# Earlier starts for the first projection of each mixer and the first dense feed-forward product: weight splits interleaved with the norm evacuation, waits made finer, filler matmuls reduced

A Trainium2 kernel in raw Bass, reviewed for correctness before it was run.

## The reference

~~~python
import math
import jax, jax.numpy as jnp
from jax import lax
import numpy as np
D_MODEL = 1024
BATCH = 1
SEQ = 256
DEPTH = 2
CHUNK = 64
HEAD_DIM = 64
RWKV_HEADS = 8
SB_HEADS = 8
RWKV_W = RWKV_HEADS * HEAD_DIM
SB_W = SB_HEADS * HEAD_DIM
D_MIX = RWKV_W + SB_W
DECAY_RANK = 32
ICLR_RANK = 32
VRES_RANK = 32
GATE_RANK = 96
D_FF = 3584
N_EXPERTS = 8
TOP_K = 2
SB_BLOCK = 128
NORM_EPS = 1e-6
LNX_EPS = 64e-5
DECAY_SCALE = math.exp(-0.5)
kernel_name = 'hybrid_rwkv7_stickbreaking_moe_block'
def _rwkv_cols(has_vres):
    return 3 * RWKV_W + DECAY_RANK + ICLR_RANK + GATE_RANK + (VRES_RANK if has_vres else 0)
def _rmsnorm(x, g):
    xf = x.astype(jnp.float32)
    y = xf * lax.rsqrt(jnp.mean(xf * xf, axis=-1, keepdims=True) + NORM_EPS)
    return (y * g.astype(jnp.float32)).astype(x.dtype)
def _heads(t, n_heads):
    return t.reshape(t.shape[:-1] + (n_heads, t.shape[-1] // n_heads))
def _token_shift(p, mu):
    prev = jnp.pad(p, ((0, 0), (1, 0), (0, 0)))[:, :-1]
    return p + mu * (prev - p)
def _rwkv7_scan(r, w, k, v, z, b):
    def step(S, inp):
        r_t, w_t, k_t, v_t, z_t, b_t = inp
        Sz = jnp.einsum('bhvk,bhk->bhv', S, z_t)
        S = S * w_t[:, :, None, :] + Sz[..., None] * b_t[:, :, None, :] + v_t[..., None] * k_t[:, :, None, :]
        return S, jnp.einsum('bhvk,bhk->bhv', S, r_t)
    B, T, H, N = r.shape
    xs = (jnp.moveaxis(r, 1, 0), jnp.moveaxis(w, 1, 0), jnp.moveaxis(k, 1, 0),
          jnp.moveaxis(v, 1, 0), jnp.moveaxis(z, 1, 0), jnp.moveaxis(b, 1, 0))
    _, ys = lax.scan(step, jnp.zeros((B, H, N, N), jnp.float32), xs)
    return jnp.moveaxis(ys, 0, 1)
def _rwkv7_group(proj, p, v_first):
    f32 = jnp.float32
    has_vres = v_first is not None
    sizes = [RWKV_W] * 3 + [DECAY_RANK, ICLR_RANK, GATE_RANK] + ([VRES_RANK] if has_vres else [])
    parts = jnp.split(_token_shift(proj, p['mu']), [int(o) for o in np.cumsum(sizes)[:-1]], axis=-1)
    r, k, v, w_dn, a_dn, g_dn = parts[:6]
    decay = jnp.exp(-DECAY_SCALE * jax.nn.sigmoid((p['decay0'] + jnp.tanh(w_dn) @ p['decay_up']).astype(f32)))
    iclr = jax.nn.sigmoid((p['iclr0'] + a_dn @ p['iclr_up']).astype(f32))
    gate = (jax.nn.sigmoid(g_dn) @ p['gate_up']).astype(f32)
    if has_vres:
        v = v + (v_first - v) * jax.nn.sigmoid(p['vres0'] + parts[6] @ p['vres_up'])
    else:
        v_first = v
    r, k, v = r.astype(f32), k.astype(f32), v.astype(f32)
    kk = _heads(k * p['k_k'], RWKV_HEADS)
    kk = kk * lax.rsqrt(jnp.maximum(jnp.sum(kk * kk, axis=-1, keepdims=True), 1e-12))
    k = k * (1.0 + (iclr - 1.0) * p['k_a'])
    rh, kh, vh = _heads(r, RWKV_HEADS), _heads(k, RWKV_HEADS), _heads(v, RWKV_HEADS)
    wh, ah = _heads(decay, RWKV_HEADS), _heads(iclr, RWKV_HEADS)
    y = _rwkv7_scan(rh, wh, kh, vh, -kk, kk * ah)
    mean = jnp.mean(y, axis=-1, keepdims=True)
    var = jnp.mean(jnp.square(y - mean), axis=-1, keepdims=True)
    y = ((y - mean) * lax.rsqrt(var + LNX_EPS)).reshape(r.shape) * p['lnx_g'] + p['lnx_b']
    bonus = (jnp.sum(rh * kh * p['r_k'], axis=-1, keepdims=True) * vh).reshape(r.shape)
    return (y + bonus) * gate, v_first
def _stick_breaking(q, k, v):
    B, T, H, N = q.shape
    f32 = jnp.float32
    qh = jnp.transpose(q, (0, 2, 1, 3)).astype(f32) * (N ** -0.5)
    kh = jnp.transpose(k, (0, 2, 1, 3)).astype(f32)
    vh = jnp.transpose(v, (0, 2, 1, 3)).astype(f32)
    nb = T // SB_BLOCK
    q_blocks = jnp.transpose(qh.reshape(B, H, nb, SB_BLOCK, N), (2, 0, 1, 3, 4))
    kpos = jnp.arange(T)
    def block(args):
        qb, i = args
        qpos = i * SB_BLOCK + jnp.arange(SB_BLOCK)
        z = jnp.einsum('bhqd,bhkd->bhqk', qb, kh)
        mask = kpos[None, :] < qpos[:, None]
        log_keep = jnp.where(mask, jax.nn.log_sigmoid(-z), 0.0)
        between = lax.cumsum(log_keep, axis=3, reverse=True) - log_keep
        att = jnp.where(mask, jnp.exp(jax.nn.log_sigmoid(z) + between), 0.0)
        return jnp.einsum('bhqk,bhkd->bhqd', att, vh)
    o = lax.map(block, (q_blocks, jnp.arange(nb)))
    return jnp.transpose(o, (1, 0, 3, 2, 4)).reshape(B, T, H, N)
def _mixer(h, p, v_first):
    proj = h @ p['w_in']
    n_rwkv = p['mu'].shape[0]
    y_a, v_first = _rwkv7_group(proj[..., :n_rwkv], p, v_first)
    q, k, v = jnp.split(proj[..., n_rwkv:], 3, axis=-1)
    o = _stick_breaking(_heads(q, SB_HEADS), _heads(k, SB_HEADS), _heads(v, SB_HEADS))
    o = o * lax.rsqrt(jnp.mean(o * o, axis=-1, keepdims=True) + NORM_EPS)
    y_b = o.reshape(h.shape[:-1] + (SB_W,)) * p['sb_g']
    y = jnp.concatenate([y_a, y_b], axis=-1).astype(h.dtype) @ p['w_out']
    return y, v_first
def _swiglu(h, w_gate, w_up, w_down):
    return (jax.nn.silu(h @ w_gate) * (h @ w_up)) @ w_down
def _moe(h, router, w_gate, w_up, w_down):
    B, T, D = h.shape
    hf = h.reshape(B * T, D)
    logits = (hf @ router).astype(jnp.float32)
    top_v, top_i = lax.top_k(logits, TOP_K)
    gates = jax.nn.softmax(top_v, axis=-1)
    dense_gate = jnp.sum(jax.nn.one_hot(top_i, N_EXPERTS, dtype=jnp.float32) * gates[..., None], axis=1)
    dense_gate = dense_gate.astype(h.dtype)
    out = jnp.zeros_like(hf)
    for e in range(N_EXPERTS):
        out = out + dense_gate[:, e:e + 1] * _swiglu(hf, w_gate[e], w_up[e], w_down[e])
    return out.reshape(B, T, D)
def _gain(key, n):
    return 1.0 + 0.05 * jax.random.normal(key, (n,), jnp.float32)
def _normal(key, shape, scale):
    return scale * jax.random.normal(key, shape, jnp.float32)
def _init_layer(key, l):
    ks = jax.random.split(key, 24)
    has_vres = l > 0
    n_rwkv = _rwkv_cols(has_vres)
    s = '_' + str(l)
    p = {}
    p['mix_pre' + s] = _gain(ks[0], D_MODEL)
    p['w_in' + s] = _normal(ks[1], (D_MODEL, n_rwkv + 3 * SB_W), D_MODEL ** -0.5)
    p['mu' + s] = jax.random.uniform(ks[2], (n_rwkv,), jnp.float32)
    p['decay0' + s] = _normal(ks[3], (RWKV_W,), 1.0)
    p['decay_up' + s] = _normal(ks[4], (DECAY_RANK, RWKV_W), DECAY_RANK ** -0.5)
    p['iclr0' + s] = _normal(ks[5], (RWKV_W,), 0.5)
    p['iclr_up' + s] = _normal(ks[6], (ICLR_RANK, RWKV_W), ICLR_RANK ** -0.5)
    p['gate_up' + s] = _normal(ks[7], (GATE_RANK, RWKV_W), GATE_RANK ** -0.5)
    if has_vres:
        p['vres0' + s] = _normal(ks[8], (RWKV_W,), 0.5)
        p['vres_up' + s] = _normal(ks[9], (VRES_RANK, RWKV_W), VRES_RANK ** -0.5)
    p['k_k' + s] = 0.85 + _normal(ks[10], (RWKV_W,), 0.05)
    p['k_a' + s] = 1.0 + _normal(ks[11], (RWKV_W,), 0.05)
    p['r_k' + s] = _normal(ks[12], (RWKV_HEADS, HEAD_DIM), 0.1)
    p['lnx_g' + s] = _gain(ks[13], RWKV_W)
    p['lnx_b' + s] = _normal(ks[14], (RWKV_W,), 0.02)
    p['sb_g' + s] = _gain(ks[15], SB_W)
    p['w_out' + s] = _normal(ks[16], (D_MIX, D_MODEL), D_MIX ** -0.5)
    p['mix_post' + s] = _gain(ks[17], D_MODEL)
    p['ffn_pre' + s] = _gain(ks[18], D_MODEL)
    if l % 2 == 0:
        p['ff_gate' + s] = _normal(ks[19], (D_MODEL, D_FF), D_MODEL ** -0.5)
        p['ff_up' + s] = _normal(ks[20], (D_MODEL, D_FF), D_MODEL ** -0.5)
        p['ff_down' + s] = _normal(ks[21], (D_FF, D_MODEL), D_FF ** -0.5)
    else:
        p['router' + s] = _normal(ks[19], (D_MODEL, N_EXPERTS), D_MODEL ** -0.5)
        p['moe_gate' + s] = _normal(ks[20], (N_EXPERTS, D_MODEL, D_FF), D_MODEL ** -0.5)
        p['moe_up' + s] = _normal(ks[21], (N_EXPERTS, D_MODEL, D_FF), D_MODEL ** -0.5)
        p['moe_down' + s] = _normal(ks[22], (N_EXPERTS, D_FF, D_MODEL), D_FF ** -0.5)
    p['ffn_post' + s] = _gain(ks[23], D_MODEL)
    return p
def setup_inputs(seed: int = 0) -> dict:
    key = jax.random.key(seed)
    ks = jax.random.split(key, DEPTH + 1)
    params = {'x': jax.random.normal(ks[0], (BATCH, SEQ, D_MODEL), jnp.float32)}
    for l in range(DEPTH):
        params.update(_init_layer(ks[l + 1], l))
    return params
def reference(x,
              mix_pre_0, w_in_0, mu_0, decay0_0, decay_up_0, iclr0_0, iclr_up_0, gate_up_0,
              k_k_0, k_a_0, r_k_0, lnx_g_0, lnx_b_0, sb_g_0, w_out_0, mix_post_0,
              ffn_pre_0, ff_gate_0, ff_up_0, ff_down_0, ffn_post_0,
              mix_pre_1, w_in_1, mu_1, decay0_1, decay_up_1, iclr0_1, iclr_up_1, gate_up_1,
              vres0_1, vres_up_1,
              k_k_1, k_a_1, r_k_1, lnx_g_1, lnx_b_1, sb_g_1, w_out_1, mix_post_1,
              ffn_pre_1, router_1, moe_gate_1, moe_up_1, moe_down_1, ffn_post_1):
    layers = [
        dict(mix_pre=mix_pre_0, w_in=w_in_0, mu=mu_0, decay0=decay0_0, decay_up=decay_up_0,
             iclr0=iclr0_0, iclr_up=iclr_up_0, gate_up=gate_up_0, k_k=k_k_0, k_a=k_a_0,
             r_k=r_k_0, lnx_g=lnx_g_0, lnx_b=lnx_b_0, sb_g=sb_g_0, w_out=w_out_0,
             mix_post=mix_post_0, ffn_pre=ffn_pre_0, ffn=(ff_gate_0, ff_up_0, ff_down_0),
             ffn_post=ffn_post_0),
        dict(mix_pre=mix_pre_1, w_in=w_in_1, mu=mu_1, decay0=decay0_1, decay_up=decay_up_1,
             iclr0=iclr0_1, iclr_up=iclr_up_1, gate_up=gate_up_1, vres0=vres0_1, vres_up=vres_up_1,
             k_k=k_k_1, k_a=k_a_1, r_k=r_k_1, lnx_g=lnx_g_1, lnx_b=lnx_b_1, sb_g=sb_g_1,
             w_out=w_out_1, mix_post=mix_post_1, ffn_pre=ffn_pre_1,
             ffn=(router_1, moe_gate_1, moe_up_1, moe_down_1), ffn_post=ffn_post_1),
    ]
    v_first = None
    for l in range(DEPTH):
        p = layers[l]
        y, v_first = _mixer(_rmsnorm(x, p['mix_pre']), p, v_first)
        x = x + _rmsnorm(y, p['mix_post'])
        hn = _rmsnorm(x, p['ffn_pre'])
        f = _swiglu(hn, *p['ffn']) if l % 2 == 0 else _moe(hn, *p['ffn'])
        x = x + _rmsnorm(f, p['ffn_post'])
    return x
_drawn_inputs = setup_inputs
def setup_inputs(seed=0):
    import zlib
    import numpy as np
    out = dict(_drawn_inputs(seed))
    spreads = {}
    factors = {}
    for name, (base, spread) in spreads.items():
        noise = np.random.default_rng([zlib.crc32(name.encode()), seed]).standard_normal(out[name].shape)
        drawn = base * np.exp(spread * noise) if base else spread * noise
        out[name] = __import__('jax').numpy.asarray(drawn.astype(out[name].dtype))
    for name, factor in factors.items():
        out[name] = (out[name] * factor).astype(out[name].dtype)
    return out
~~~

## The kernel before

This version passed the check below.

Parts that the change does not touch are left out, as marked.

~~~python
import math
from contextlib import ExitStack
import numpy as np
import concourse.bass as bass
import concourse.mybir as mybir
F32, F32R, I32 = mybir.dt.float32, mybir.dt.float32r, mybir.dt.int32
ALU, ACT, AX = mybir.AluOpType, mybir.ActivationFunctionType, mybir.AxisListType
P = 128
TOK, D, F = 256, 1024, 3584
TT = TOK // P
KD = D // P
HD = 64
RW = 512
G = RW // P
NSB = 8
LO_WA, LO_G = 64, 96
RANK = 32
NE, BIG, SMALL, EXTRA = 8, 96, 64, 6
SEL = BIG + SMALL
COLS, SMALL_AT, LAST_AT = 24, 12, 24
MAX_PAIRS = NE // 2 + EXTRA
FB = 512
NB = F // FB
FT = 256
NF = F // FT
NC = TOK // HD
MID = HD // 2 - 1
LEVELS = 6
DECAY_SCALE = math.exp(-0.5)
NORM_EPS, LNX_EPS = 1e-6, 64e-5
MASKED = -1e30
EXP_LN_TABLE = 6
ROW = dict(mu=0, decay0=14, iclr0=18, vres0=22, k_k=26, k_a=30, r_k=34, lnx_g=38, lnx_b=42, sb_g=46,
           mix_pre=50, ffn_pre=58)
NROWS = 66
LAYER_INPUTS = ["mix_pre", "w_in", "mu", "decay0", "decay_up", "iclr0", "iclr_up", "gate_up", "k_k",
                "k_a", "r_k", "lnx_g", "lnx_b", "sb_g", "w_out", "mix_post", "ffn_pre"]
INPUTS = (["x"] + [n + "_0" for n in LAYER_INPUTS + ["ff_gate", "ff_up", "ff_down", "ffn_post"]]
          + [n + "_1" for n in LAYER_INPUTS + ["vres0", "vres_up", "router", "moe_gate", "moe_up",
                                               "moe_down", "ffn_post"]])
SIGNALS = """x_loaded params_loaded prepared cols_mm cols_ready coef_ready ups_zero ups_loaded
# ... lines 42 to 60 left out
class Stream:
    def __init__(self, s, part, token_tiles, slot0, credit):
        self.T, self.slot0, self.credit = token_tiles, slot0, credit
        self.gu_loaded = [s[part + "gu_loaded0"], s[part + "gu_loaded1"]]
# ... lines 65 to 76 left out
def build(nc, a, out):
    with ExitStack() as ctx:
        s = {n: ctx.enter_context(nc.semaphore(n)) for n in SIGNALS}
        mw_loaded = [s[f"mw_loaded{i}"] for i in range(4)]
        bank = [ctx.enter_context(nc.psum_tensor(f"bank{i}", [P, 512], F32)) for i in range(8)]
# ... lines 82 to 201 left out
        def post_tmp(m, t, half):
            return scr[:, t, half] if m in (0, 2) else xn_half(t, half)
        ff = Stream(s, "ff_", 2, 1, 0)
        def each_pair(eng, step):
            step(0, False, True)
# ... lines 207 to 213 left out
        FIRST_BIG_BANKS = (3, 4)
        def first_big(j):
            return bank[FIRST_BIG_BANKS[j]][:, 0:4 * BIG].rearrange("p (k n) -> p k n", n=BIG)
        SCATTER_BANKS, LAST_BANKS, LAST_SEL_BANK = (2, 7, 3, 4), (2, 0, 3, 4), 1
        def merge_no(l, level, r):
            return (l * (LEVELS - 1) + level - 1) * 2 + r
        halves = [slice(i * HD, (i + 1) * HD) for i in range(2)]
        def chunk(c):
            return slice(c * HD, (c + 1) * HD)
        def head(h):
            return slice(h * HD, (h + 1) * HD)
        def pair_of_heads(g):
            return slice(g * P, (g + 1) * P)
        def square(of, r, hh, q):
            return of[:, r, hh, q]
        def inverse(r, hh, q):
            return ddT[:, r, hh, 0, q]
        def inverse_t(r, hh, q):
            return ddT[:, r, hh, 1, q]
        NORM_BUSY, ROUTE_BUSY, MERGE_BUSY = (18, 21, 22, 11, 3, 13), (19, 4), (8, 6)
        block = ctx.enter_context(nc.Block())
        PIECES = 13
        PRODUCED = (2, 4, 6, 8, 10, 12, 14, 16, 18, 20, 22, 23, 25)
        PROJ = PRODUCED[-1]
        def piece_width(l, p):
            return width(l) - 3 * RW if p == 6 else FT
        def piece_at(l, p):
            return p * FT if p <= 6 else width(l) + (p - 7) * FT
        def piece_slot(l, p):
            return (p + 2 * l) % 4
        def piece_load(l, p):
            return sum(piece_slot(m, q) == piece_slot(l, p) for m in range(l + 1) for q in range(PIECES)
                       if (m, q) <= (l, p))
        def piece_used(eng, l, p):
            eng.wait_ge(s["proj_mm"], PROJ * l + PRODUCED[p])
        def in_raw(of, l, p):
            slot = piece_slot(l, p)
            return of[:, slot // 2, :, slot % 2 * FT:slot % 2 * FT + piece_width(l, p)]
        def in_hi(l, p):
            slot = piece_slot(l, p)
            return (w_hi01, w_hi23)[slot // 2][:, slot % 2, :, 0:piece_width(l, p)]
# ... lines 255 to 272 left out
        def _(sp):
            sp.dma_start(x[:], a["x"][0].rearrange("(t p) d -> p t d", p=P)).then_inc(s["x_loaded"], 16)
            def mixer_loads(l):
                for p in range(PIECES):
                    if p >= 4:
                        piece_used(sp, l, p - 4)
                    elif l == 1:
                        sp.wait_ge(s["ff_gu_lo"], 2 * (NF - 1 + p // 2))
                    src = L("w_in", l)[:, piece_at(l, p):piece_at(l, p) + piece_width(l, p)]
                    sp.dma_start(in_raw(raw_gu, l, p), src.rearrange("(k p) n -> p k n", p=P)
                                 ).then_inc(mw_loaded[piece_slot(l, p)], 16)
                    if l == 0 and p == 3:
                        sp.wait_ge(s["params_loaded"], 16 * 13)
                        load_rows(sp, 1)
                for half in range(2):
                    piece_used(sp, l, 11 + half)
                    sp.dma_start(raw_gu[:, (9 * l + 7 + half) % 2],
                                 L("w_out", l)[:, half * RW:(half + 1) * RW].rearrange("(k p) n -> p k n", p=P)
                                 ).then_inc(s["wo_loaded"], 16)
# ... lines 292 to 497 left out
        def _(act):
# ... lines 499 to 523 left out
            def norm(n):
                l, gain = n // 2, ROW["ffn_pre" if n % 2 else "mix_pre"]
                for k in range(KD):
# ... lines 527 to 531 left out
                    nc.scalar.activation(dst, src, ACT.Copy, scale=cols[l][:, gain + k:gain + k + 1]
                                         ).then_inc(s["xT_act"], 1)
            def split_w(l, p):
                act.wait_ge(mw_loaded[piece_slot(l, p)], 16 * piece_load(l, p))
                if p >= 4:
                    piece_used(act, l, p - 4)
                elif l:
                    act.wait_ge(s["ff_dn_mm"], 2 * NF)
                nc.scalar.copy(in_hi(l, p), in_raw(raw_gu, l, p)).then_inc(s["w_hi"], 1)
            def mixer(l):
                def block_bank(b, m=P, n=TOK):
# ... lines 543 to 705 left out
                for i in range(2):
                    norm_roots(2 + i, sq_rw[:, i * 512:(i + 1) * 512], 2 + i, 0)
            def post_tile(m, t, last_pair=None):
                for half in range(2):
                    if m == 3:
                        act.wait_ge(s["acc_added" if t else "scatter_mm"], last_pair * 4 + 4 * t + half + 1)
                    if m in (0, 2):
                        act.wait_ge(s["wo_mm"], 4 * (m // 2) + 2 * t + half + 1)
                    elif m == 1:
                        act.wait_ge(s["ff_dn_mm"], 2 * NF - 1 + t)
                    nc.scalar.activation(post_tmp(m, t, half), post_src(m, t, half), ACT.Square,
                                         accum_out=pss[:, t, half:half + 1]).then_inc(s["post_sq"], 1)
                act.wait_ge(s["post_ms"], 2 * m + t + 1)
                root("post_rstd", t)
            def post_then_norm(m):
                for t in range(TT):
                    post_tile(m, t)
                    norm_tile(m + 1, t)
                if m == 0:
                    split_gu(ff, ff.slot0, 0, 1, first=True, pieces=(0,))
                if m == 1:
                    split_w(1, 0)
                norm(m + 1)
            def split_gu(q, slot, tile, load, first=False, pieces=(0, 1)):
                act.wait_ge(q.gu_loaded[slot], load * 32)
                if not first:
                    act.wait_ge(q.gu_mm, tile * q.T - q.T)
                for piece in pieces:
                    k = slice(piece * KD // 2, (piece + 1) * KD // 2)
                    nc.scalar.copy(gu_hi[:, slot, k], raw_gu[:, slot, k]).then_inc(q.gu_hi, 1)
            def split_d(q, slot, tile, load, first=False):
                act.wait_ge(q.d_loaded[slot], load * 16)
                if not first:
                    act.wait_ge(q.dn_mm, tile * q.T - q.T)
                nc.scalar.copy(d_hi[:, slot], raw_d[:, slot]).then_inc(q.d_hi, 1)
            def silu_of(q, u, v):
                act.wait_ge(q.gu_mm, u + 1)
# ... lines 743 to 747 left out
            def tiles(q, f0, load0, u0, local, next_split=True):
                for w in range(2):
                    slot, nxt = (w + q.slot0) % 2, (w + 1 + q.slot0) % 2
                    if next_split or w == 0:
                        split_gu(q, nxt, f0 + w + 1, load0 + 1 + w, first=local + w == 0)
                    for t in range(q.T):
                        v = (w * q.T + t) % 2
                        u = u0 + w * q.T + t
                        silu_of(q, u, v)
                        if not (local == 0 and w == 0 and t == 0):
                            hT_of(q, u - 1, 1 - v)
                    split_d(q, slot, f0 + w, load0 + 1, first=local + w < 2)
            act.wait_ge(s["x_loaded"], 16)
            for t in range(TT):
                norm_tile(0, t)
            columns(0)
            split_w(0, 0)
            act.wait_ge(s["cols_ready"], 1)
            norm(0)
            mixer(0)
            post_then_norm(0)
            split_gu(ff, ff.slot0, 0, 1, first=True, pieces=(1,))
            tiles(ff, 0, 0, 0, 0)
            with act.Fori(1, NF // 2 - 1) as j:
                tiles(ff, 2 * j, j, 4 * j, 2)
            tiles(ff, NF - 2, NF // 2 - 1, 2 * NF - 4, 2, next_split=False)
            hT_of(ff, 2 * NF - 1, 1)
            exp_ln_table()
            post_then_norm(1)
            mixer(1)
            post_then_norm(2)
            act.wait_ge(s["mixed"], 16)
            def split_gate(b):
                for piece in range(2):
                    act.wait_ge(s["big_gate_loaded" + "01"[piece]], b * 16 + 16)
                    k = slice(piece * KD // 2, (piece + 1) * KD // 2)
                    nc.scalar.copy(gate_hi[:, k], big_gate[:, k]).then_inc(s["big_gate_hi"], 1)
            def split_up(b):
                for piece in range(2):
                    act.wait_ge(s["big_up_loaded" + "01"[piece]], b * 16 + 16)
                    k = slice(piece * KD // 2, (piece + 1) * KD // 2)
                    nc.scalar.copy(up_hi[:, k], big_up[:, k]).then_inc(s["big_up_hi"], 1)
            def split_down(b):
                act.wait_ge(s["big_down_loaded"], b * 16 + 16)
                for piece in range(2):
                    c = slice(2 * piece, 2 * piece + 2)
                    nc.scalar.copy(down_hi[:, c], big_down[:, c]).then_inc(s["big_down_hi"], 1)
            def gathered(n, j):
                act.wait_ge(s["gather_mm"], n * 3 + j + 1)
                ks = slice(3 * j, min(3 * j + 3, KD))
                got = bank[(0, 1, 5)[j]][:, 0:(ks.stop - ks.start) * SEL].rearrange("p (k n) -> p k n", n=SEL)
                nc.scalar.copy(xg_hi[:, ks], got[:, :, 0:BIG])
# ... lines 800 to 828 left out
            def pair_step(i, last, first):
# ... lines 830 to 853 left out
                end = i * NB + NB - 1
                if not last:
                    gathered(i + 1, 0)
                    gathered(i + 1, 1)
                small_hT(end)
                if not last:
                    gathered(i + 1, 2)
                    split_gate(end + 1)
# ... lines 862 to 869 left out
        def _(dve):
# ... lines 871 to 878 left out
                c = ROW["k_a"]
                TSop(coef[l][:, 0:14], cols[l][:, 0:14], -1.0, 1.0, ALU.mult, ALU.add)
                TSop(coef[l][:, 14:18], cols[l][:, c:c + G], -1.0, 1.0, ALU.mult, ALU.add
                     ).then_inc(s["coef_ready"], 1)
            def norm_tile(n, t):
                dve.wait_ge(s["sq_done"], 2 * n + t + 1)
                TSop(ms[:, t:t + 1], ss[:, t:t + 1], 1.0 / D, NORM_EPS, ALU.mult, ALU.add
                     ).then_inc(s["ms_done"], 1)
                dve.wait_ge(s["rstd_done"], 2 * n + t + 1)
                TSop(xn[:, t], x[:, t], rstd[:, t:t + 1], None, ALU.mult).then_inc(s["xn_ready"], 1)
            def norm(n):
                l, gain = n // 2, ROW["ffn_pre" if n % 2 else "mix_pre"]
                for k in range(KD):
                    if n == 3 and k // 2 % 2 == 0:
                        continue
                    dve.wait_ge(s["xT_mm"], 4 * n + k // 2 + 1)
                    src = bank[k // 2][:, (k % 2) * TOK:(k % 2 + 1) * TOK]
                    col = cols[l][:, gain + k:gain + k + 1]
                    if n < 3:
                        dve.wait_ge(s["xT_act"], KD * n + 2 * (k // 2) + 2)
                        STT(xT_lo[:, k], src, col, xT_hi[:, k].bitcast(F32), ALU.mult, ALU.subtract
                            ).then_inc(s["xT_dve"], 1)
                    else:
                        TSop(xnT[:, k], src, col, None, ALU.mult).then_inc(s["xT_dve"], 1)
            def split_w(l, p):
                dve.wait_ge(s["w_hi"], PIECES * l + p + 1)
                TTop(in_raw(w_lo, l, p), in_raw(raw_gu, l, p), in_hi(l, p).bitcast(F32), ALU.subtract
                     ).then_inc(s["w_lo"], 1)
            def mixer(l):
                col = lambda name, g: cols[l][:, ROW[name] + g:ROW[name] + g + 1]
                split_w(l, 1)
                for b in range(14):
                    m = P if b < 12 else low_m(l, b)
                    dst = rkv[:, b] if b < 8 else vtile(l, b - 8) if b < 12 else lw[0:m, b - 12]
                    dve.wait_ge(s["shift_act"], 14 * l + b + 1)
                    STT(dst[:, 1:TOK], bank[4 + b % 4][0:m, 0:TOK - 1], cols[l][0:m, b:b + 1],
                        dst[:, 1:TOK], ALU.mult, ALU.add).then_inc(s["shifted"], 1)
                    if b % 2 == 0:
                        split_w(l, b // 2 + 2)
                    if l == 0 and b == 7:
                        coefficients(1)
                dve.wait_ge(s["shifted"], 14 * l + 14)
                for g in range(G):
                    last = TSop(kk[:, g], rkv[:, 4 + g], col("k_k", g), None, ALU.mult)
                last.then_inc(s["kkr_done"], 1)
                split_w(l, 9)
                for g in range(G):
                    dve.wait_ge(s["dec_done"], l * G + g + 1)
# ... lines 927 to 930 left out
                link(TTop(by_chunk(cum[:]), by_chunk(cum[:]), smid[:].unsqueeze(3).to_broadcast([P, G, NC, HD]),
                          ALU.subtract))
                TTop(sig[:], cum[:], sig[:], ALU.subtract).then_inc(s["cd_done"], 1)
                for g in range(G):
                    link(TSop(vscr(g), icl[:, g], col("k_a", g), coef[l][:, 14 + g:15 + g], ALU.mult,
                              ALU.add))
                    last = TTop(rkv[:, 4 + g], rkv[:, 4 + g], vscr(g), ALU.mult)
                link(last)
                split_w(l, 10)
                dve.wait_ge(s["kkn_mm"], l + 1)
                for i in range(2):
                    last = TSop(rn[:, 2 * i:2 * i + 2], bank[i][:].rearrange("p (g n) -> p g n", g=2),
                                1e-12, None, ALU.max)
                last.then_inc(s["nn_done"], 1)
                split_w(l, 11)
                dve.wait_ge(s["rn_done"], l + 1)
                link(TTop(kk[:], kk[:], rn[:], ALU.mult))
# ... lines 948 to 955 left out
                TTop(icl[:], icl[:], cum[:], ALU.mult)
                split_w(l, 12)
                link(TTop(zr8[:, :, 1], fold(rkv[:, 0:4]), fold(pdec[:]), ALU.mult))
                for g in range(G):
# ... lines 960 to 1049 left out
                for i in range(2):
                    dve.wait_ge(s["mean_mm"], 2 * l + i + 1)
                    y2 = yo[:, 2 * i:2 * i + 2]
                    TTop(y2, y2, bank[i][:].rearrange("p (g n) -> p g n", g=2), ALU.subtract
                         ).then_inc(s["centred"], 1)
                dve.wait_ge(s["centred"], 2 * l + 2)
# ... lines 1056 to 1071 left out
                for half in range(2):
                    last = STT(post_tmp(m, t, half), post_src(m, t, half), rstd[:, t:t + 1],
                               gpost[:, half * 512:(half + 1) * 512], ALU.mult, ALU.mult)
                link(last)
            def post_add(m, t):
                for half in range(2):
                    last = TTop(x_half(t, half), x_half(t, half), post_tmp(m, t, half), ALU.add)
                last.then_inc(s["x_ready"], 1)
            def post_tile(m, t):
                post_mean(m, t)
                post_scale(m, t)
                post_add(m, t)
            def post_then_norm(m):
                for t in range(TT):
                    post_tile(m, t)
                    norm_tile(m + 1, t)
                if m == 0:
                    split_gu(ff, ff.slot0, 0, None, pieces=(0,))
                if m == 1:
                    split_w(1, 0)
                norm(m + 1)
            def split_gu(q, slot, tile, load, first=False, pieces=(0, 1)):
                for piece in pieces:
                    dve.wait_ge(q.gu_hi, 2 * tile + piece + 1)
                    k = slice(piece * KD // 2, (piece + 1) * KD // 2)
                    TTop(gu_lo[:, slot, k], raw_gu[:, slot, k], gu_hi[:, slot, k].bitcast(F32), ALU.subtract
                         ).then_inc(q.gu_lo, 1)
            def split_d(q, slot, tile, load, first=False):
                dve.wait_ge(q.d_hi, tile + 1)
                TTop(d_lo[:, slot], raw_d[:, slot], d_hi[:, slot].bitcast(F32), ALU.subtract
                     ).then_inc(q.d_lo, 1)
            def h_of(q, u, v):
                dve.wait_ge(q.silu, u + 1)
                TTop(h[:, v], silu[:, v], bank[v][:, FT:2 * FT], ALU.mult).then_inc(q.h_done, 1)
            def hT_of(q, u, v):
                dve.wait_ge(q.hT_hi, u + 1)
                TTop(hT_lo[:, v], bank[2 + v][:, 0:2 * P].rearrange("p (c n) -> p c n", n=P),
                     hT_hi[:, v].bitcast(F32), ALU.subtract).then_inc(q.hT_lo, 1)
            def tiles(q, f0, load0, u0, local, next_split=True):
                for w in range(2):
                    slot, nxt = (w + q.slot0) % 2, (w + 1 + q.slot0) % 2
                    if next_split or w == 0:
                        split_gu(q, nxt, f0 + w + 1, None)
                    for t in range(q.T):
                        v = (w * q.T + t) % 2
                        u = u0 + w * q.T + t
                        h_of(q, u, v)
                        if not (local == 0 and w == 0 and t == 0):
                            hT_of(q, u - 1, 1 - v)
                    split_d(q, slot, f0 + w, None)
            for t in range(TT):
                norm_tile(0, t)
            split_w(0, 0)
            dve.wait_ge(s["cols_ready"], 1)
            norm(0)
            coefficients(0)
            dve.wait_ge(s["prepared"], 4)
            for i, rows_ in enumerate(halves):
                nc.vector.tensor_copy(score_mask[rows_], up_mask[rows_, :, rows_])
                nc.vector.tensor_copy(first_mask[rows_, 0], wide_masks[rows_, LEVELS, rows_])
                nc.vector.tensor_copy(first_mask[rows_, 1], wide_masks[rows_, 0, rows_])
                nc.vector.tensor_copy(level_mask[rows_], wide_masks[rows_, 1:LEVELS, rows_])
                last = nc.vector.tensor_copy(ident2[rows_], ident[rows_, rows_])
            last.then_inc(s["masks_ready"], 1)
            dve.wait_ge(s["masks_ready"], 1)
            link(nc.vector.tensor_tensor_scan(iota1[:], ones[:], ones[:], 0.0, ALU.mult, ALU.add))
            mixer(0)
            post_then_norm(0)
            split_gu(ff, ff.slot0, 0, None, pieces=(1,))
            tiles(ff, 0, 0, 0, 0)
            with dve.Fori(1, NF // 2 - 1) as j:
                tiles(ff, 2 * j, j, 4 * j, 2)
            tiles(ff, NF - 2, None, 2 * NF - 4, 2, next_split=False)
            hT_of(ff, 2 * NF - 1, 1)
            post_then_norm(1)
            mixer(1)
# ... lines 1148 to 1153 left out
            def split_gate(b):
                for piece in range(2):
                    dve.wait_ge(s["big_gate_hi"], b * 2 + piece + 1)
                    k = slice(piece * KD // 2, (piece + 1) * KD // 2)
                    TTop(gate_lo[:, k], big_gate[:, k], gate_hi[:, k].bitcast(F32), ALU.subtract
                         ).then_inc(s["big_gate_lo"], 1)
            def split_up(b):
                for piece in range(2):
                    dve.wait_ge(s["big_up_hi"], b * 2 + piece + 1)
                    k = slice(piece * KD // 2, (piece + 1) * KD // 2)
                    TTop(up_lo[:, k], big_up[:, k], up_hi[:, k].bitcast(F32), ALU.subtract
                         ).then_inc(s["big_up_lo"], 1)
            def split_down(b, pieces=(0, 1)):
                for piece in pieces:
                    dve.wait_ge(s["big_down_hi"], b * 2 + piece + 1)
                    c = slice(2 * piece, 2 * piece + 2)
                    TTop(down_lo[:, c], big_down[:, c], down_hi[:, c].bitcast(F32), ALU.subtract
                         ).then_inc(s["big_down_lo"], 1)
            split_gate(0)
            dve.wait_ge(s["router_mm"], 1)
            R = lambda i: route[:, i].rearrange("p (t e) -> p t e", t=TT)
# ... lines 1175 to 1193 left out
            link(TTop(picked, pick1, pick2, ALU.add))
            TTop(diff, second, best, ALU.subtract).then_inc(s["picks_done"], 1)
            dve.wait_ge(s["gates_exp"], 1)
            link(TSop(g1, diff, 1.0, None, ALU.add))
# ... lines 1198 to 1246 left out
            for j in range(2):
                dve.wait_ge(s["xg_small"], j + 1)
                TTop(xg_lo[:, 4 * j:4 * j + 4, 0:BIG], first_big(j), xg_hi[:, 4 * j:4 * j + 4].bitcast(F32),
                     ALU.subtract).then_inc(s["xg_lo"], j + 1)
            split_up(0)
            link(TTop(over[:], cnt_s[:].unsqueeze(1).to_broadcast([P, 2, NE]), caps[:], ALU.is_gt))
# ... lines 1253 to 1295 left out
            def big_hT(b):
                dve.wait_ge(s["big_hT_hi"], b + 1)
                TTop(hT_big_lo[:], bank[2][:, 0:4 * BIG].rearrange("p (c n) -> p c n", n=BIG),
                     hT_big_hi[:].bitcast(F32), ALU.subtract).then_inc(s["big_hT_lo"], 1)
            def pair_step(i, last, first):
                select_gates(i)
# ... lines 1302 to 1304 left out
                for u in range(NB):
# ... lines 1306 to 1320 left out
                    TTop(h_small[:], h_small[:], bank[5][:, FB // 2:FB], ALU.mult).then_inc(s["small_h"], 1)
                if not last:
                    for j in range(3):
                        gathered(i + 1, j)
# ... lines 1325 to 1339 left out
        def _(pe):
# ... lines 1341 to 1345 left out
            def norm(n):
                for t in range(TT):
                    if n == 0 and t:
                        columns(0)
                    if n == 2 and t == 0:
                        keep_busy(bank[2], NORM_BUSY[0])
                    elif n and t:
                        keep_busy(bank[5 if n == 2 else 7], NORM_BUSY[1])
                    pe.wait_ge(s["xn_ready"], 2 * n + t + 1)
                    for k in range(KD):
                        at_c = (k % 2) * TOK + t * P
                        last = nc.tensor.transpose(bank[k // 2][:, at_c:at_c + P],
                                                   xn[:, t, k * P:(k + 1) * P], ident[:])
                        if t and k % 2:
                            last.then_inc(s["xT_mm"], 1)
                keep_busy(bank[5 if n == 2 else 7], NORM_BUSY[1 + n if n else 5])
            def mixer(l):
                W = lambda half: raw_gu[:, (9 * l + 7 + half) % 2]
                def split(p):
                    pe.wait_ge(s["w_lo"], PIECES * l + p + 1)
                def project(b, p, c0, m):
                    if l == 0 and b == 2:
                        pe.wait_ge(s["cols_ready"], 1)
                    if b >= 4:
                        if b - 4 < 14:
                            pe.wait_ge(s["shifted"], 14 * l + b - 3)
                        else:
                            pe.wait_ge(s["sb_copied"], 10 * l + b - 17)
                    hi, lo, o = in_hi(l, p), in_raw(w_lo, l, p), bank[4 + b % 4][0:m, 0:TOK]
                    for k in range(KD):
                        if b == 0:
                            pe.wait_ge(s["xT_dve"], 2 * KD * l + k + 1)
                        mm(o, hi[:, k, c0:c0 + m], xT_hi[:, k], start=k == 0, stop=False)
                        mm(o, lo[:, k, c0:c0 + m], xT_hi[:, k], start=False, stop=False)
                        last = mm(o, hi[:, k, c0:c0 + m], xT_lo[:, k], start=False, stop=k == KD - 1)
                    last.then_inc(s["proj_mm"], 1)
                    return last
                def project_piece(p, b):
                    split(p)
                    for i in range(2):
                        project(b + i, p, i * P, P)
                for p in range(6):
                    project_piece(p, 2 * p)
                    if l == 0 and p == 3:
                        columns(1)
                split(6)
                project(12, 6, 0, LO_WA)
                project(13, 6, LO_WA, low_m(l, 13))
                project_piece(7, 14)
                pe.wait_ge(s["ups_loaded"], [48, 112][l])
                pe.wait_ge(s["lw_ready"], 2 * l + 1)
                for g in range(G):
                    ch = slice(g * P, (g + 1) * P)
                    mm(bank[g][:, 0:TOK], up_dec[0:LO_WA, ch], lw[0:LO_WA, 0], start=True, stop=True)
                    mm(bank[g][:, TOK:2 * TOK], up_icl[0:LO_WA, ch], lw[0:LO_WA, 0], start=True, stop=True
# ... lines 1401 to 1404 left out
                for g in range(G):
                    pe.wait_ge(s["dec_done"], l * G + g + 1)
                    ch = slice(g * P, (g + 1) * P)
                    last = mm(bank[g][:, 0:TOK], up_gate[0:mg, ch], lw[0:mg, 1], start=True, stop=True)
                    if l:
                        last = mm(bank[g][:, TOK:2 * TOK], up_vres[0:mg, ch], lw[0:mg, 1], start=True,
                                  stop=True)
                    last.then_inc(s["upB_mm"], 1)
                split(9)
                project(18, 9, 0, P)
                pe.wait_ge(s["kksq_done"], l + 1)
# ... lines 1416 to 1421 left out
                def project_sbv(p):
                    split(p)
                    hi, lo = in_hi(l, p), in_raw(w_lo, l, p)
                    for t in range(TT):
                        pe.wait_ge(s["sb_copied"], 10 * l + 5 + t)
                        tok, o = slice(t * P, (t + 1) * P), bank[6 + t][:, (p - 11) * FT:(p - 10) * FT]
                        for k in range(KD):
                            mm(o, xT_hi[:, k, tok], hi[:, k], start=k == 0, stop=False, skip_group_check=True)
# ... lines 1430 to 1650 left out
                def project_out(t, half, k0, first):
                    for k in range(k0, k0 + G):
                        pe.wait_ge(s["mixed"], l * KD + (k - G if k >= G else k + G) + 1)
                        last = mm(post_src(2 * l, t, half), yo[:, k, t * P:(t + 1) * P],
                                  W(half)[:, k], start=first and k == k0,
                                  stop=not first and k == k0 + G - 1)
                    return last
                pe.wait_ge(s["wo_loaded"], 32 * (l + 1))
                project_out(0, 0, G, True)
                pe.wait_ge(s["yT_done"], (l + 1) * NC)
                for i in range(2):
                    mm(bank[i][:], heads64[:], yo[:, 2 * i:2 * i + 2], start=True, stop=True
                       ).then_inc(s["mean_mm"], 1)
                project_out(0, 1, G, True)
                pe.wait_ge(s["sq2_done"], 2 * l + 2)
                head_means(sq_rw, 2)
                project_out(1, 0, G, True)
                project_out(1, 1, G, True)
                for t in range(TT):
                    for half in range(2):
                        project_out(t, half, 0, False).then_inc(s["wo_mm"], 1)
            def gu_products(q, u, v, slot, wait_split, tile, wait_bank):
                if wait_split:
                    pe.wait_ge(q.gu_lo, 2 * tile + 1)
                if wait_bank:
                    pe.wait_ge(q.h_done, u - 1)
                t = v
                for k in range(KD):
                    if wait_split and k == KD // 2:
                        pe.wait_ge(q.gu_lo, 2 * tile + 2)
                    hi = xT_hi[:, k, t * P:(t + 1) * P]
                    lo = xT_lo[:, k, t * P:(t + 1) * P]
                    mm(bank[v][:], hi, gu_hi[:, slot, k], start=k == 0, stop=False)
                    mm(bank[v][:], hi, gu_lo[:, slot, k], start=False, stop=False)
                    last = mm(bank[v][:], lo, gu_hi[:, slot, k], start=False, stop=k == KD - 1)
                last.then_inc(q.gu_mm, 1)
            def transposes(q, u, v):
                pe.wait_ge(q.h_done, u + 1)
                for c in range(2):
                    last = nc.tensor.transpose(bank[2 + v][:, c * P:(c + 1) * P], h[:, v, c * P:(c + 1) * P],
                                               ident[:])
                last.then_inc(q.tr_mm, 1)
            def down_products(q, u, v, slot, tile, wait_split, first, final):
                pe.wait_ge(q.hT_lo, u + 1)
# ... lines 1695 to 1697 left out
                for half in range(2):
                    cl = slice(half * 512, (half + 1) * 512)
                    for c in range(2):
                        o = bank[y0 + half][:]
                        st, fi = first and c == 0, final and c == 1
                        mm(o, hT_hi[:, v, c], d_hi[:, slot, c, cl], start=st, stop=False)
                        mm(o, hT_hi[:, v, c], d_lo[:, slot, c, cl], start=False, stop=False)
                        last = mm(o, hT_lo[:, v, c], d_hi[:, slot, c, cl], start=False, stop=fi)
                last.then_inc(q.dn_mm, 1)
            def tiles(q, f0, load0, u0, local, next_split=True):
                for w in range(2):
                    slot = (w + q.slot0) % 2
                    for t in range(q.T):
                        i = w * q.T + t
# ... lines 1712 to 1717 left out
                        if ul >= 2:
                            back = 2 // q.T
                            down_products(q, u - 2, v, (w - back + q.slot0) % 2, f0 + w - back, t == 0,
                                          ul - 2 < q.T, False)
            def tiles_end(q, u_end, f_end):
                pe.wait_ge(q.hT_lo, u_end - 1)
                transposes(q, u_end - 1, 1)
                slot_last = (NF - 1 + q.slot0) % 2
                slot_prev = slot_last if q.T == 2 else 1 - slot_last
                down_products(q, u_end - 2, 0, slot_prev, f_end - 2 // q.T, True, False, True if q.T == 2
                              else False)
                down_products(q, u_end - 1, 1, slot_last, f_end - 1, q.T == 1, False, True)
            def keep_busy(at, products):
                for _ in range(products):
                    mm(at[:, 0:P], ident[:], ident[:], start=True, stop=True, skip_group_check=True)
            pe.wait_ge(s["prepared"], 3)
            norm(0)
            mixer(0)
            norm(1)
            pe.wait_ge(s["xT_dve"], 16)
            tiles(ff, 0, 0, 0, 0)
            with pe.Fori(1, NF // 2 - 1) as j:
                tiles(ff, 2 * j, j, 4 * j, 2)
            tiles(ff, NF - 2, None, 2 * NF - 4, 2)
            tiles_end(ff, 2 * NF, NF)
            norm(2)
            mixer(1)
            norm(3)
            pe.wait_ge(s["xT_act"], 28)
            pe.wait_ge(s["xT_dve"], 28)
            pe.wait_ge(s["router_loaded"], 16)
            for t in range(TT):
                for k in range(KD):
                    last = mm(bank[6][:, t * NE:(t + 1) * NE], xnT[:, k, t * P:(t + 1) * P], router[:, k],
                              start=k == 0, stop=k == KD - 1)
            last.then_inc(s["router_mm"], 1)
            keep_busy(bank[5], ROUTE_BUSY[0])
            pe.wait_ge(s["picks_done"], 1)
            picked = route[:, 6].rearrange("p (t e) -> p t e", t=TT)
# ... lines 1757 to 1904 left out
def kernel(**inputs):
# ... lines 1906 to 1909 left out
    for name in INPUTS:
        array = np.ascontiguousarray(inputs[name])
        arrays["in_" + name] = array
        aps[name] = nc.dram_tensor("in_" + name, array.shape, mybir.dt.from_np(array.dtype),
                                   kind="ExternalInput").ap()
    out = nc.dram_tensor("out_0", (1, TOK, D), F32, kind="ExternalOutput").ap()
# ... lines 1916 to 1919 left out
~~~

## The change

The change shortens the PE's idle time around the norms. The high/low split of the first weight piece is cut into halves or quarters and moved in between the norm steps on ACT and DVE. The PE then waits for each k-slice of the normalised transpose as it needs it, instead of for the whole split or all of `xT`. Because the PE now starts real work sooner, fewer `keep_busy` products are needed to cover the gap.

~~~diff
--- before.py
+++ after.py
@@ -229,9 +229,9 @@
         def inverse(r, hh, q):
             return ddT[:, r, hh, 0, q]
         def inverse_t(r, hh, q):
             return ddT[:, r, hh, 1, q]
-        NORM_BUSY, ROUTE_BUSY, MERGE_BUSY = (18, 21, 22, 11, 3, 13), (19, 4), (8, 6)
+        NORM_BUSY, ROUTE_BUSY, MERGE_BUSY = (18, 21, 8, 4, 3, 8), (19, 4), (8, 6)
         block = ctx.enter_context(nc.Block())
         PIECES = 13
         PRODUCED = (2, 4, 6, 8, 10, 12, 14, 16, 18, 20, 22, 23, 25)
         PROJ = PRODUCED[-1]
@@ -719,13 +719,13 @@
                 root("post_rstd", t)
             def post_then_norm(m):
                 for t in range(TT):
                     post_tile(m, t)
+                    if m == 1 and t == 1:
+                        split_w(1, 0)
                     norm_tile(m + 1, t)
                 if m == 0:
                     split_gu(ff, ff.slot0, 0, 1, first=True, pieces=(0,))
-                if m == 1:
-                    split_w(1, 0)
                 norm(m + 1)
             def split_gu(q, slot, tile, load, first=False, pieces=(0, 1)):
                 act.wait_ge(q.gu_loaded[slot], load * 32)
                 if not first:
@@ -759,10 +759,10 @@
                     split_d(q, slot, f0 + w, load0 + 1, first=local + w < 2)
             act.wait_ge(s["x_loaded"], 16)
             for t in range(TT):
                 norm_tile(0, t)
+            split_w(0, 0)
             columns(0)
-            split_w(0, 0)
             act.wait_ge(s["cols_ready"], 1)
             norm(0)
             mixer(0)
             post_then_norm(0)
@@ -890,8 +890,13 @@
                 l, gain = n // 2, ROW["ffn_pre" if n % 2 else "mix_pre"]
                 for k in range(KD):
                     if n == 3 and k // 2 % 2 == 0:
                         continue
+                    if k % 4 == 0 and n < 2:
+                        if n == 0:
+                            split_first(0, k // 4)
+                        else:
+                            split_dense(k // 4)
                     dve.wait_ge(s["xT_mm"], 4 * n + k // 2 + 1)
                     src = bank[k // 2][:, (k % 2) * TOK:(k % 2 + 1) * TOK]
                     col = cols[l][:, gain + k:gain + k + 1]
                     if n < 3:
@@ -903,8 +908,22 @@
             def split_w(l, p):
                 dve.wait_ge(s["w_hi"], PIECES * l + p + 1)
                 TTop(in_raw(w_lo, l, p), in_raw(raw_gu, l, p), in_hi(l, p).bitcast(F32), ALU.subtract
                      ).then_inc(s["w_lo"], 1)
+            def split_first(l, half):
+                dve.wait_ge(s["w_hi"], PIECES * l + 1)
+                k = slice(half * KD // 2, (half + 1) * KD // 2)
+                low = TTop(in_raw(w_lo, l, 0)[:, k], in_raw(raw_gu, l, 0)[:, k], in_hi(l, 0)[:, k].bitcast(F32),
+                           ALU.subtract)
+                if half:
+                    low.then_inc(s["w_lo"], 1)
+            def split_dense(half):
+                dve.wait_ge(ff.gu_hi, 1)
+                k = slice(half * KD // 4, (half + 1) * KD // 4)
+                low = TTop(gu_lo[:, ff.slot0, k], raw_gu[:, ff.slot0, k], gu_hi[:, ff.slot0, k].bitcast(F32),
+                           ALU.subtract)
+                if half:
+                    low.then_inc(ff.gu_lo, 1)
             def mixer(l):
                 col = lambda name, g: cols[l][:, ROW[name] + g:ROW[name] + g + 1]
                 split_w(l, 1)
                 for b in range(14):
@@ -1083,13 +1102,13 @@
                 post_add(m, t)
             def post_then_norm(m):
                 for t in range(TT):
                     post_tile(m, t)
+                    if m == 1 and t == 1:
+                        split_first(1, 0)
                     norm_tile(m + 1, t)
-                if m == 0:
-                    split_gu(ff, ff.slot0, 0, None, pieces=(0,))
                 if m == 1:
-                    split_w(1, 0)
+                    split_first(1, 1)
                 norm(m + 1)
             def split_gu(q, slot, tile, load, first=False, pieces=(0, 1)):
                 for piece in pieces:
                     dve.wait_ge(q.gu_hi, 2 * tile + piece + 1)
@@ -1120,9 +1139,8 @@
                             hT_of(q, u - 1, 1 - v)
                     split_d(q, slot, f0 + w, None)
             for t in range(TT):
                 norm_tile(0, t)
-            split_w(0, 0)
             dve.wait_ge(s["cols_ready"], 1)
             norm(0)
             coefficients(0)
             dve.wait_ge(s["prepared"], 4)
@@ -1374,15 +1392,18 @@
                     hi, lo, o = in_hi(l, p), in_raw(w_lo, l, p), bank[4 + b % 4][0:m, 0:TOK]
                     for k in range(KD):
                         if b == 0:
                             pe.wait_ge(s["xT_dve"], 2 * KD * l + k + 1)
+                            if k == KD // 2:
+                                split(p)
                         mm(o, hi[:, k, c0:c0 + m], xT_hi[:, k], start=k == 0, stop=False)
                         mm(o, lo[:, k, c0:c0 + m], xT_hi[:, k], start=False, stop=False)
                         last = mm(o, hi[:, k, c0:c0 + m], xT_lo[:, k], start=False, stop=k == KD - 1)
                     last.then_inc(s["proj_mm"], 1)
                     return last
                 def project_piece(p, b):
-                    split(p)
+                    if p:
+                        split(p)
                     for i in range(2):
                         project(b + i, p, i * P, P)
                 for p in range(6):
                     project_piece(p, 2 * p)
@@ -1669,14 +1690,19 @@
                 for t in range(TT):
                     for half in range(2):
                         project_out(t, half, 0, False).then_inc(s["wo_mm"], 1)
             def gu_products(q, u, v, slot, wait_split, tile, wait_bank):
-                if wait_split:
+                begins = not wait_bank and v == 0
+                if wait_split and not begins:
                     pe.wait_ge(q.gu_lo, 2 * tile + 1)
                 if wait_bank:
                     pe.wait_ge(q.h_done, u - 1)
                 t = v
                 for k in range(KD):
+                    if begins:
+                        pe.wait_ge(s["xT_dve"], KD + k + 1)
+                        if k == 2:
+                            pe.wait_ge(q.gu_lo, 1)
                     if wait_split and k == KD // 2:
                         pe.wait_ge(q.gu_lo, 2 * tile + 2)
                     hi = xT_hi[:, k, t * P:(t + 1) * P]
                     lo = xT_lo[:, k, t * P:(t + 1) * P]
@@ -1733,9 +1759,8 @@
             pe.wait_ge(s["prepared"], 3)
             norm(0)
             mixer(0)
             norm(1)
-            pe.wait_ge(s["xT_dve"], 16)
             tiles(ff, 0, 0, 0, 0)
             with pe.Fori(1, NF // 2 - 1) as j:
                 tiles(ff, 2 * j, j, 4 * j, 2)
             tiles(ff, NF - 2, None, 2 * NF - 4, 2)
~~~

## The check

The check is the build for the chip, then a run in the instruction-level simulator with its race detector on. The run must end, and the outputs must be finite and agree with the reference within bounds. The ways it can end:

A. it passes
B. a data race: two accesses to the same memory (SBUF, PSUM or DRAM) that nothing orders, a PSUM bank conflict among them
C. a semaphore race: a wait that different increments can meet, or an increment or clear that is not ordered with a wait and can change what the wait sees
D. deadlock or hang: instructions wait on each other for ever, whether the build finds the cycle, the simulator stops, or the run times out
E. NaN or inf turns up in an output or on the way
F. wrong values: finite, but they differ from the reference by more than the check allows
G. a read of memory that was never written or still holds another tile's data, or an access out of bounds
H. the build refuses the kernel: no space, an operand or instruction that the hardware rules do not allow, or a check of the builder such as low-precision accumulation
I. the chip stops the program with an error

## The review, before the run

**First projection, layer 0.**
- `split(p)` is skipped for p = 0. For k = 0..3 the PE reads `lo[:, k]` behind only `pe.wait_ge(s["xT_dve"], 2 * KD * l + k + 1)`.
- DVE runs `split_first(0, 0)` before the STT of k = 0, so `xT_dve` >= 1 covers that half. The kernel already relies on a later DVE increment covering earlier DVE writes (`last.then_inc`).
- At k = 4, `split(0)` waits `w_lo` >= 1, which `split_first(0, 1)` gives. `in_hi` is covered through DVE's wait on `w_hi`.
- The output goes to bank 4, while the norm's transposes are in banks 0..3. Safe.

**First projection, layer 1.**
- Layer 0 leaves `w_lo` at 13 and `split_first(1, 1)` makes it 14. The PE waits for 14 at k = 4.
- Both halves precede norm(2) on DVE, so `xT_dve` >= 17 covers them.
- ACT's `split_w(1, 0)` still waits `ff_dn_mm` >= 2*NF, which `post_tile(1, 1)` has already required. No cycle: SP's load of that piece waits only for `ff_gu_lo` >= 26.

**ACT's `split_w(0, 0)` before `columns(0)`.** It needs only its load. Safe.

**`ff_gu_lo` counts.** `split_dense(1)` gives 1 and `split_gu(..., pieces=(1,))` gives 2, so there are still two per tile. The loop waits and SP's thresholds are unchanged. Slices 0:2, 2:4 and 4:8 match the PE's waits at k = 0, k = 2 and k = 4.

**`begins`.** It should hold only for unit 0: later units either have v = 1 or wait for the bank. Unit 1 writes bank 1 after unit 0 has waited `xT_dve` >= 16, so banks 1..3 are free by then.

**PSUM bank 0 at the start of the dense feed-forward (least trust).**
- norm(1) on the PE transposes into `bank[k // 2]`, two k-slices per bank. Bank 0 holds k = 0 in columns 0..255 and k = 1 in columns 256..511.
- DVE reads them one at a time: `src = bank[k // 2][:, (k % 2) * TOK:(k % 2 + 1) * TOK]`, with one `xT_dve` increment each.
- Before the change, `pe.wait_ge(s["xT_dve"], 16)` stood in front of `tiles`. That wait made `xT` ready and also released banks 0..3. It is deleted.
- norm(0) leaves `xT_dve` at 8. Unit 0 with k = 0 now waits for `KD + k + 1` = 9, which is only norm(1)'s first STT.
- The PE then issues `mm(bank[v][:], hi, gu_hi[:, slot, k], start=k == 0, ...)` with v = 0. This writes all 512 columns of bank 0.
- DVE's STT for k = 1, which makes `xT_dve` 10, still has to read `bank[0][:, 256:512]`. The PE waits for 10 only after its three k = 0 products. Nothing orders that read against those writes.
- ACT's reads of bank 0 are safe, since DVE's first STT waited `xT_act` >= 10, that is ACT's k = 0 and k = 1.
- The `keep_busy` products in bank 7 add time but no ordering, and the change cuts them from 22 to 8.

This is a write-after-read race on columns 256..511, between PE and DVE on one bank in all quadrants. The Trainium skill's PSUM page calls such simultaneous access a collision that corrupts reads. If the PE came first, `xT_lo[:, 1]` would be formed from gate/up partial sums. The projection escapes only because its output is bank 4. Waiting for KD + 2 before the first product would free bank 0.

**Numerics and build.** The arithmetic is the same. The sliced operands follow existing forms such as `gu_hi[:, slot, k].bitcast(F32)`. No new buffers appear.

Chances: A 4%, B 88%, C 2%, D 2%, E 0.5%, F 2%, G 0.5%, H 0.5%, I 0.5%.

Forecast: B

## The result

The version failed with a data race.

~~~text
PsumBankConflict: PSUM bank conflict (core 0): PE WRITE(bank0) and the earlier DVE READ(bank0) both use PSUM bank 0, partitions 0-31, and nothing orders them: the earlier instruction is DVE instruction #200 and engine PE is only synchronized with DVE instructions through #199. Two engines may not access one 2048-byte PSUM bank within the same 32-partition quadrant at the same time, reads included and whether or not their bytes overlap (here partitions 0-127 on DVE and 0-127 on PE): the bank is one single-ported RAM per partition and the hardware does not arbitrate. On trn2 the NEFF runs to completion and NRT reports TRAINIUM_NC_ERROR_TYPE_PSUM_COLLISION (NRT_EXEC_COMPLETED_WITH_ERR, code 1004), a colliding read can return corrupted data and a colliding Activation or DVE write is mostly dropped; measured for every pairing of a PE write, an Activation read or write and a DVE read or write in one block, clean across quadrants and across banks. Order the two with a semaphore wait, or put them on different banks. (neuron-cc's scheduler fences such pairs, in a pass concourse does not run; Tile serializes the accesses to each PSUM bank.)
Prior Instruction I-3178 : DVE TensorScalarPtr wait:S[xT_act]>=10 out=[dt.float32r@xT_lo_54_set+256:[[2048, 128], [1, 256]]] in=[dt.float32@bank0_set+256:[[512, 128], [1, 256]], dt.float32@cols0_67_set+59:[[66, 128], [1, 1]], dt.float32@xT_hi_53_set+256:[[2048, 128], [1, 256]]] op0=AluOpType.mult reverse0=False op1=AluOpType.subtract reverse1=False apply_transpose=False is_tensor_scalar_addr=False is_scalar_tensor_tensor=True is_tensor_tensor_scan=False negate_second_output=False  update:S[xT_dve]++1
Current Instruction I-6323 :  PE Matmult wait:S[xT_dve]>=9 out=[dt.float32@bank0_set:[[512, 128], [1, 512]]] in=[dt.float32r@gu_hi_120_set+4096:[[8192, 128], [1, 512]], dt.float32r@xT_hi_53_set:[[2048, 128], [1, 128]]] start_tensor_calc=True stop_tensor_calc=False tile_size=(128, 128) tile_position=(0, 0) 
~~~

## The repair

A later version passed the same check. Against the failing version:

~~~diff
--- before.py
+++ after.py
@@ -1693,19 +1693,19 @@
             def gu_products(q, u, v, slot, wait_split, tile, wait_bank):
                 begins = not wait_bank and v == 0
                 if wait_split and not begins:
                     pe.wait_ge(q.gu_lo, 2 * tile + 1)
                 if wait_bank:
                     pe.wait_ge(q.h_done, u - 1)
                 t = v
                 for k in range(KD):
                     if begins:
-                        pe.wait_ge(s["xT_dve"], KD + k + 1)
+                        pe.wait_ge(s["xT_dve"], KD + max(k + 1, 2))
                         if k == 2:
                             pe.wait_ge(q.gu_lo, 1)
                     if wait_split and k == KD // 2:
                         pe.wait_ge(q.gu_lo, 2 * tile + 2)
                     hi = xT_hi[:, k, t * P:(t + 1) * P]
                     lo = xT_lo[:, k, t * P:(t + 1) * P]
                     mm(bank[v][:], hi, gu_hi[:, slot, k], start=k == 0, stop=False)
                     mm(bank[v][:], hi, gu_lo[:, slot, k], start=False, stop=False)
                     last = mm(bank[v][:], lo, gu_hi[:, slot, k], start=False, stop=k == KD - 1)
~~~

## Why

The fault is one lost wait. `norm(1)` on the PE transposes into `bank[k // 2]`, so bank 0 holds k = 0 in columns 0 to 255 and k = 1 in columns 256 to 511. DVE empties the two with separate STT instructions, each adding one to `xT_dve`.

The failing version deletes `pe.wait_ge(s["xT_dve"], 16)` from in front of `tiles(ff, 0, 0, 0, 0)`. That line did two jobs. It said that all of `xT` was ready, and it kept the PE out of banks 0 to 3 until DVE had finished reading them. The replacement, `pe.wait_ge(s["xT_dve"], KD + k + 1)`, still does the first job, one slice at a time, but it no longer keeps the PE out of bank 0.

The numbers match the message:

- `norm(0)` leaves `xT_dve` at 8. For k = 0 the new wait is 8 + 0 + 1 = 9, the tool's `wait:S[xT_dve]>=9`.
- The PE instruction writes `bank0_set:[[512, 128], [1, 512]]` with `start_tensor_calc=True`. Its moving operand starts at `gu_hi` + 4096, which is slot 1 (8 × 512 elements per slot), k = 0. It is the first product of unit 0.
- The DVE instruction reads `bank0_set+256`, takes its gain from `cols0` + 59 (58 for `ffn_pre`, plus 1) and writes `xT_lo` + 256. It is the STT of k = 1 in `norm(1)`. Its `S[xT_act]>=10` is 8 × 1 + 0 + 2.

Of the STTs of `norm(1)`, a value of 9 proves only the k = 0 one finished. The k = 1 STT, which raises the count to 10, may still be reading bank 0 when the PE writes all 512 columns. The message says that PE is synchronised with DVE "only" through #199 while the reader is #200. That fits two neighbouring STTs with one increment each. The PE does wait for 10, but only at k = 1, after the three k = 0 products have been issued.

The repair is `pe.wait_ge(s["xT_dve"], KD + max(k + 1, 2))`. For k = 0 the wait becomes 10, for k = 1 it stays 10, and from k = 2 on nothing changes. Ten means that both DVE readers of bank 0 have completed. It also covers ACT for k = 0 and k = 1, because those STTs waited for `xT_act` 10. This is a real cure, since it orders the write after the last read. Unit 1 needs nothing more: its first product into bank 1 comes after unit 0 has waited for 8 + 7 + 1 = 16.

The diff shown changes no other line, and the repaired version passed. So the following had no part in the fault:

- the smaller `NORM_BUSY` counts;
- `split_first` and `split_dense`;
- the moved `split_w` calls;
- the `gu_lo` wait at k = 2;
- the `split` wait moved to k = 4 in `project`, whose b = 0 output goes to bank 4.

The larger filler counts would not have helped either, because matmuls into bank 7 add time and no order.

The message speaks of missing order. It does not show whether the two accesses overlapped in simulated time, or whether any value came out wrong. How much of the intended overlap the repair gives up is not shown either.

## On a chip

Yes, it could do harm: the Trainium skill's PSUM page says that a TensorE write and a VectorE read of one bank and quadrant at the same time raise `PSUM_COLLISION` (status 1004) and can give the reader wrong data. Here the bytes overlap as well, so by the code a late STT would form `xT_lo[:, 1]` from the new partial sums. Whether the two would meet in time on a chip was not run.

## The review in hindsight

The review named the fault, the two instructions and the cure. The deciding step was to ask what the deleted wait had protected besides `xT`: "That wait made `xT` ready and also released banks 0..3." It then counted the new wait as 9 against the 10 that releases bank 0, and noticed that one product writes all 512 columns of the bank.

Its cure, "Waiting for KD + 2 before the first product would free bank 0", is what the repair does.

One closing was softer than it reads. That `begins` "should hold only for unit 0" depends partly on how `tiles` passes `wait_bank`, and those lines are left out. The passing version keeps that expression unchanged, so it did no harm.

## What to carry to other kernels

When one coarse wait is replaced by finer ones, list everything that the old wait ordered: the data made ready, and also the buffers or PSUM banks that it released for reuse. For each engine that reads the bank, count the value at which its last read has finished, and compare it with the value waited for before the first write. For PSUM do this per bank and quadrant: a matmul that consumes only slice k = 0 may still overwrite a bank from which slice k = 1 has not yet been read.
